# A change to a kernel

A Trainium2 kernel in raw Bass for eight cores. Each change is traced through the code before it is run; then its result is given, and at the end why.

## The inputs

From the reference program:

~~~python
D_MODEL = 1024
BATCH = 2
SEQ = 8192
DEPTH = 1
MEM_LEN = 256
EPS = 1e-6
LRU_WIDTH = 512
LRU_BLOCKS = 8
LRU_BLOCK = LRU_WIDTH // LRU_BLOCKS
CONV_WIDTH = 4
LRU_C = 8.0
MLA_HEADS = 8
QK_NOPE = 64
QK_ROPE = 32
QK_HEAD = QK_NOPE + QK_ROPE
V_DIM = 64
Q_LORA = 256
KV_LORA = 128
MLA_WIDTH = MLA_HEADS * V_DIM
ROPE_THETA = 10000.0
Q_BLOCK = 128
MIX_WIDTH = LRU_WIDTH + MLA_WIDTH
OFF_Y = LRU_WIDTH
OFF_CQ = 2 * LRU_WIDTH
OFF_CKV = OFF_CQ + Q_LORA
OFF_KR = OFF_CKV + KV_LORA
IN_COLS = OFF_KR + QK_ROPE
MEM_HEADS = 4
MEM_HEAD_DIM = 128
MEM_WIDTH = MEM_HEADS * MEM_HEAD_DIM
D_FF = 2816
FFN_CONV = 3
def setup_inputs(seed: int = 0) -> dict:
    key = jax.random.key(seed)
    ks = iter(jax.random.split(key, 40))
    f32 = jnp.float32
    def w(shape, fan_in):
        return jax.random.normal(next(ks), (DEPTH,) + shape, f32) * (fan_in ** -0.5)
    def gain(shape):
        return 1.0 + 0.05 * jax.random.normal(next(ks), (DEPTH,) + shape, f32)
    def bias(shape):
        return 0.01 * jax.random.normal(next(ks), (DEPTH,) + shape, f32)
    x = jax.random.normal(next(ks), (BATCH, SEQ, D_MODEL), f32)
    mem = jax.random.normal(next(ks), (BATCH, MEM_LEN, D_MODEL), f32)
    positions = jnp.broadcast_to(jnp.arange(SEQ, dtype=jnp.int32)[None, :], (BATCH, SEQ))
    u = jax.random.uniform(next(ks), (DEPTH, 2, LRU_WIDTH), f32, 0.9, 0.999)
    s = u ** (1.0 / LRU_C)
    lru_lambda = jnp.log(s) - jnp.log1p(-s)
    return {
        "x": x,
        "mem": mem,
        "positions": positions,
        "attn_norm": gain((D_MODEL,)),
        "w_in": w((D_MODEL, IN_COLS), D_MODEL),
        "lru_conv_w": w((2, CONV_WIDTH, LRU_WIDTH), CONV_WIDTH),
        "lru_conv_b": bias((2, LRU_WIDTH)),
        "lru_w_a": w((2, LRU_BLOCKS, LRU_BLOCK, LRU_BLOCK), LRU_BLOCK),
        "lru_b_a": bias((2, LRU_WIDTH)),
        "lru_w_i": w((2, LRU_BLOCKS, LRU_BLOCK, LRU_BLOCK), LRU_BLOCK),
        "lru_b_i": bias((2, LRU_WIDTH)),
        "lru_lambda": lru_lambda,
        "q_a_norm": gain((Q_LORA,)),
        "w_uq": w((Q_LORA, MLA_HEADS * QK_HEAD), Q_LORA),
        "kv_a_norm": gain((KV_LORA,)),
        "w_ukv": w((KV_LORA, MLA_HEADS * (QK_NOPE + V_DIM)), KV_LORA),
        "mla_q_norm": gain((QK_HEAD,)),
        "mla_k_norm": gain((QK_HEAD,)),
        "lru_out_norm": gain((LRU_WIDTH,)),
        "mla_out_norm": gain((MLA_WIDTH,)),
        "w_out": w((MIX_WIDTH, D_MODEL), MIX_WIDTH),
        "mem_attn_norm": gain((D_MODEL,)),
        "mem_norm": gain((D_MODEL,)),
        "w_mem_q": w((D_MODEL, MEM_WIDTH), D_MODEL),
        "w_mem_kv": w((D_MODEL, 2 * MEM_WIDTH), D_MODEL),
        "mem_q_norm": gain((MEM_HEAD_DIM,)),
        "mem_k_norm": gain((MEM_HEAD_DIM,)),
        "w_mem_o": w((MEM_WIDTH, D_MODEL), MEM_WIDTH),
        "ffn_norm": gain((D_MODEL,)),
        "w_up": w((D_MODEL, 2 * D_FF), D_MODEL),
        "ffn_conv_w": w((FFN_CONV, 2 * D_FF), FFN_CONV),
        "ffn_conv_b": bias((2 * D_FF,)),
        "w_down": w((D_FF, D_MODEL), D_FF),
    }
~~~

## The kernel

This version passes the check below. Parts that the changes do not touch are left out, as marked.

~~~python
import numpy as np
from contextlib import ExitStack
import concourse.bass as bass
import concourse.mybir as mybir
from concourse.bass_utils import run_bass_kernel_spmd
F32 = mybir.dt.float32
BF16 = mybir.dt.bfloat16
I32 = mybir.dt.int32
AF = mybir.ActivationFunctionType
ALU = mybir.AluOpType
EPS = 1e-6
D = 1024
# ... lines 13 to 20 left out
    def tick(self, *name):
        self.n += 1
        self.seen[name] = self.n
        return 1
# ... lines 25 to 28 left out
    def at(self, *name):
        return self.known[name] if self.known else 1
# ... lines 31 to 76 left out
def _write(CH, known, seen):
    NB = CH // 512
    NKEY = 4 * CH
    NKT = NKEY // 128
    NKB = NKEY // 512
    NOWN = CH + 2
    NTL = CH // 128
# ... lines 84 to 86 left out
        return nc.dram_tensor(name, list(shape), dt, kind="ExternalInput").ap()
# ... lines 88 to 107 left out
    with ExitStack() as st:
        ASZ = 53200
        arena = st.enter_context(nc.sbuf_tensor("arena", [128, ASZ], F32))
        psum = st.enter_context(nc.psum_tensor("psum", [128, 8 * 512], F32))
        ps = [psum[:, 512 * i:512 * (i + 1)] for i in range(8)]
        def sig(name):
            return Signal(st, nc, name, known, seen)
        regs = [[0, ASZ]]
# ... lines 116 to 124 left out
        def bf(n):
            m = (n + 1) // 2
            o = words(m)
            return arena[:, o:o + m].bitcast(BF16)[:, 0:n]
# ... lines 129 to 143 left out
        ONESF = f32(128)
# ... lines 145 to 151 left out
        NT_J = bf(D)
        NT_H = [bf(D) for _ in range(2)]
        NT_S = [f32(2) for _ in range(2)]
        POSB = [f32(512) for _ in range(2)]
        NB2 = CH // 512 + 2
        nt_end = regs[0][0]
# ... lines 158 to 165 left out
        CKVN = bf(NKEY)
        KT = [bf(NKEY)]
        kt0_end = regs[0][0]
# ... lines 169 to 176 left out
        CQN3 = bf(2 * NOWN).rearrange("p (c t) -> p c t", c=2)
        keep_end = regs[0][0]
# ... lines 179 to 200 left out
        regs[0][0] = xr_o
# ... lines 202 to 217 left out
        WQA4 = bf(2 * 8 * 128).rearrange("p (k h c) -> p k h c", k=2, h=8)
        WUKV = bf(1024)
        on_o = regs[0][0]
# ... lines 221 to 224 left out
        VV3 = [bf(NKT * 128).rearrange("p (t c) -> p t c", c=128)]
        ksq_o = regs[0][0]
        KSQ = bf(NKEY)
        kt1_o = regs[0][0]
# ... lines 229 to 231 left out
        for _ in range(2):
# ... lines 233 to 238 left out
        QAF, QE1, QE2 = (b.bitcast(F32) for b in (NT_J, NT_H[0], NT_H[1]))
        QRB = POSB[0]
        QDG = POSB[1]
# ... lines 242 to 261 left out
        WOM3 = bf(4 * D).rearrange("p (h d) -> p h d", h=4)
        regs[:] = [[kt0_end + 2 * NOWN, keep_end]]
        WOL3 = bf(4 * D).rearrange("p (c d) -> p c d", c=4)
        regs[:] = [[kt0_end, kt0_end + 2 * NOWN]]
        WMO3 = bf(4 * D).rearrange("p (h d) -> p h d", h=4)
        H1T3 = [NT_X[0], bf(8 * 512)]
        nx_o = nt_o + D
        H1T3[0] = arena[:, nx_o:nx_o + 2 * D].bitcast(BF16)
        H1T3 = [x.rearrange("p (k t) -> p k t", k=8) for x in H1T3]
        regs[:] = [[kt0_end + 2 * NOWN, keep_end]]
        DRB = [f32(512) for _ in range(2)]
        DRD = [f32(512) for _ in range(2)]
        posb_o = nt_end - 1024
        OMT3 = [arena[:, posb_o:posb_o + 1024], GBC]
        OMT3 = [x.bitcast(BF16).rearrange("p (h t) -> p h t", h=4) for x in OMT3]
        regs[:] = [[oc_o, oc_o + 1024]]
        DPT3 = [bf(1024).rearrange("p (m t) -> p m t", m=2) for _ in range(2)]
        DSQ = [SQO[:, 512 * i:512 * i + 512] for i in range(2)]
        regs[:] = [[kt1_o, qt_end]]
# ... lines 281 to 297 stand in the diff
        pp_in, gbc_in, wmkv_in, wuq_in, wukv_in = (sig(n) for n in ("pp_in", "gbc_in", "wmkv_in", "wuq_in", "wukv_in"))
        x_in = [sig("x_in%d" % i) for i in range(2)]
        pos_in = [sig("pos_in%d" % i) for i in range(1)]
        p_mm, p_out, p_act, stash, q_tab = (sig(n) for n in ("p_mm", "p_out", "p_act", "stash", "q_tab"))
# ... lines 302 to 314 left out
        qk, ex, pv, acc_out, o_rec, o_mul, side = (sig(n) for n in ("qk", "ex", "pv", "acc_out", "o_rec", "o_mul", "side"))
        bk_mm, bk_sq, bk_ss, rk, bv_mm, bq_mm, bq_w, bq_ss, bq_rb, bq_pow, bq_bc, hs_mm, hs_ex, ho_mm, ho_w = (
            sig(n) for n in ("bk_mm", "bk_sq", "bk_ss", "rk", "bv_mm", "bq_mm", "bq_w", "bq_ss", "bq_rb", "bq_pow", "bq_bc", "hs_mm", "hs_ex", "ho_mm", "ho_w"))
        on_sq, on_ss, on_g, rtok, rsum, tailr = (sig(n) for n in ("on_sq", "on_ss", "on_g", "rtok", "rsum", "tailr"))
        wol_in, wom_in, cl_mm, cm_mm, cm_add = (sig(n) for n in ("wol_in", "wom_in", "cl_mm", "cm_mm", "cm_add"))
# ... lines 320 to 330 left out
        KB = K1 + NB + 1
# ... lines 332 to 337 left out
        NL = len(wins)
# ... lines 339 to 378 left out
        nqb = len(qblocks)
        NP = CH // 1024
        NT_ALL = 8 * NP * NKT
        def side_steps(h):
            for kb in range(NKB):
                yield ("k", h, kb)
                yield ("kss", h, kb - 1) if kb else None
# ... lines 386 to 408 stand in the diff
                yield None
                yield ("ssh", h)
        def halo_steps(h):
            for j in range(hparts(h)):
                yield ("hq", h, j)
# ... lines 414 to 416 left out
            yield ("hx", h)
            yield None
            for j in range(hparts(h)):
                yield ("hp", h, j)
# ... lines 421 to 427 stand in the diff
                      13: [("mkd", 1), ("mks", 2), ("mk", 3)], 14: [("mkd", 2), ("mks", 3), ("mv", 0)], 15: [("mkd", 3), ("mv", 1)]}
            for kb in range(NKB):
                yield ("k", kb)
                if kb >= 2:
                    yield ("kss", kb - 2)
                yield from beside.get(kb, ())
            yield ("kss", NKB - 2)
            yield ("q", 0)
            yield ("kss", NKB - 1)
            yield ("rk",)
            yield from [("v", 0), ("qss", 0), ("v", 1), ("q", 1), ("qn", 0), ("v", 2), ("qss", 1), ("v", 3), ("q", 2), ("qn", 1), ("v", 4),
                        ("qss", 2), ("v", 5), ("q", 3), ("qn", 2), ("v", 6), ("qss", 3), ("v", 7), ("q", 4), ("qn", 3), ("qss", 4), ("qn", 4)]
        pre_list = list(pre_steps())
        pre_bank, pre_before = {}, {}
        for st_ in pre_list:
            if st_[0] in ("k", "v") or st_[0] == "q" and st_[1] < 3:
                n_ = len(pre_bank)
                pre_bank[st_] = n_ % 4
                pre_before[st_] = list(pre_bank)[n_ - 4] if n_ >= 4 else None
        pre_bank["q", 3], pre_bank["q", 4] = 6, 7
        def attention_steps():
            for h in range(8):
                ahead = list(side_steps(h + 1)) if h < 7 else last_side()
                if h == 0:
                    ahead = [None] * 5 + list(halo_steps(0)) + ahead
                for p in range(NP):
                    for t in range(NKT):
                        i = (h * NP + p) * NKT + t
                        Q = i // NKT
# ... lines 457 to 461 left out
                        if i >= 2:
                            yield ("pv", (i - 2) // (NP * NKT), i - 2)
                        if t == 1 and Q >= 1:
                            yield ("out", (Q - 1) // NP, Q - 1)
                        if Q >= 1 and t in (26, 30, 34, 38):
                            yield ("rec", (Q - 1) // NP, Q - 1, (t - 26) // 4)
                        if Q >= 1 and t == 41:
                            yield ("mul", (Q - 1) // NP, Q - 1)
                        if Q >= 1 and (Q - 1) // NP % 2 and t in (43, 45):
                            yield ("sq" if t == 43 else "ssq", (Q - 1) // NP, Q - 1)
                for u in ahead:
                    if u:
                        yield u
# ... lines 475 to 486 stand in the diff
                if 0 <= s < NU:
                    yield ("q", s)
                if s == -2 or 0 <= s + 1 < NTL:
                    yield ("cm", NTL if s == -2 else s + 1)
# ... lines 491 to 528 left out
            if st_[0] in ("t1", "t3"):
                cd_before["bank2", st_] = prev
                prev = st_
        side_bank = {}
        side_before = {}
# ... lines 534 to 549 stand in the diff
            else:
                pe.wait_ge(p_out.s, p_out.at("qn", nqb - 1))
        c_tiles = [(i * 128, 128) for i in range(NTL)] + [(CH, 2)]
        HS = 8 * NP * NKT - NP * NKT
        NW = len(WINS)
        E_ALL = 22 * NW
        def e_last(r):
            return (R0[r] + ROUNDS[r]) * NW - 1
        def e_steps():
            for r in range(NR + 1):
                downs = [("dn", r - 1, ti, half) for ti in range(NTL) for half in range(2)] if r else []
                ups = ROUNDS[r] * NW if r < NR else 0
# ... lines 562 to 600 left out
        def sp_program(sp):
# ... lines 602 to 616 left out
            sp.wait_ge(side.s, side.at("ssh", 7))
            sp.wait_ge(qk.s, qk.at(HS - 1))
            sp.wait_ge(pv.s, pv.at(HS - 1))
            for n, ti in enumerate([NTL] + list(range(NTL))):
                o0, rows = c_tiles[ti]
                if n >= 4:
                    sp.wait_ge(xt_in[n % 4].s, xt_in[n % 4].at(([NTL] + list(range(NTL)))[n - 4]))
                src = xo[o0:o0 + rows, :] if ti < NTL else xh[0:2, :]
                sp.dma_start(out=XT[ti][0:rows], in_=src).then_inc(xt_in[n % 4].s, xt_in[n % 4].tick16(ti))
            sp.dma_start(out=GB2, in_=gvec[1, :].partition_broadcast(128)).then_inc(gb2_in.s, gb2_in.tick16("g"))
            sp.wait_ge(qk.s, qk.at(8 * NP * NKT - 1))
# ... lines 628 to 633 left out
        def pool_program(pool):
# ... lines 635 to 641 left out
            pool.memset(ONESF, 1.0).then_inc(consts.s, consts.tick("all"))
            pool_stage_a(pool)
            end_of_stage(pool, 1)
            pool.memset(VV3[1][:, :, 64:128], 1.0).then_inc(b_init.s, b_init.tick("v", 1))
# ... lines 646 to 648 left out
            pool.memset(VV3[0][:, :, 64:128], 1.0).then_inc(b_init.s, b_init.tick("v", 0))
            pool.dma_start(out=WMQ3, in_=w_mq.rearrange("(k p) c -> p k c", p=128)).then_inc(wmq_in.s, wmq_in.tick16("w"))
            for h in range(1, 8):
                for qi in range(nqb - 1):
                    pool.wait_ge(side.s, side.at("qss", h, qi))
                    pool.tensor_tensor(out=RQ, in0=RQ, in1=NEGH[:, 0:4], op=ALU.pow).then_inc(bq_pow.s, bq_pow.tick(h, qi))
            pool.wait_ge(side.s, side.at("ssh", 7))
            pool.dma_start(out=WOL3, in_=w_out[0:512, :].rearrange("(c p) d -> p c d", p=128)).then_inc(wol_in.s, wol_in.tick16("w"))
            pool.dma_start(out=WOM3, in_=w_out[512:1024, :].rearrange("(h p) d -> p h d", p=128)).then_inc(wom_in.s, wom_in.tick16("w"))
            pool.wait_ge(cl_mm.s, cl_mm.at(NTL - 1, 1))
# ... lines 659 to 663 left out
            for r in range(NR):
# ... lines 665 to 671 left out
                pool.dma_start(out=WDNG3[r % 2][:, 0:gp, :], in_=w_dn[j0 * 128:(j0 + gp) * 128, :].rearrange("(j p) d -> p j d", p=128)).then_inc(
# ... lines 673 to 677 left out
        def pool_stage_a(pool):
# ... lines 679 to 687 left out
            for i in A_ITERS:
# ... lines 689 to 736 left out
                if i == KB - 2:
                    pool.wait_ge(pj_mm.s, pj_mm.at(KB - 1, 5))
                    for c2 in range(2):
                        pool.dma_start(out=WQA4[:, c2, :, 0:96], in_=w_uq[c2 * 128:(c2 + 1) * 128, :].rearrange("p (h c) -> p h c", h=8)).then_inc(
# ... lines 741 to 765 left out
        def pe_stage_a(pe):
# ... lines 767 to 790 left out
            for i in A_ITERS:
# ... lines 792 to 795 left out
                for u in norms(i):
# ... lines 797 to 809 left out
                    elif what == "ss":
                        n = blk(k)[3]
                        pe.wait_ge(xsq.s, xsq.at(k))
                        sq = XHSQ3 if k == KB - 1 else XSQ3
                        for kc in range(8):
                            ins = pe.matmul(bank[:, 0:n], lhsT=ONESB[:, 0:128], rhs=sq[:, kc, :], start=(kc == 0), stop=(kc == 7))
                    else:
                        pe.wait_ge(lo_sq.s, lo_sq.at(k))
                        lo, n, sq = (0, 2, HESQ3) if k == NL else (own_part(k)[0], wins[k][3], LOSQ3)
# ... lines 819 to 832 left out
        def pe_head0(pe):
            def bank_free(step):
                before = pre_before[step]
                if before:
                    what, n = before
                    done = p_act if what == "v" else p_out
                    pe.wait_ge(done.s, done.at("qb" if what == "q" else what, n))
            pe.wait_ge(ident.s, ident.at("id"))
            pe.wait_ge(wukv_in.s, wukv_in.at("w"))
            for step in pre_list:
                what = step[0]
                if what == "k":
                    c0 = step[1] * 512
                    bank_free(step)
                    pe.matmul(ps[pre_bank[step]], lhsT=WUKV[:, 0:128], rhs=CKVN[:, c0:c0 + 512], start=True, stop=True).then_inc(
                        p_mm.s, p_mm.tick(*step))
                elif what == "kss":
                    kb = step[1]
                    pe.wait_ge(p_act.s, p_act.at("k", kb))
                    pe.wait_ge(kt_rope.s, kt_rope.at("sq"))
# ... lines 853 to 862 left out
                elif what == "q":
                    qi = step[1]
                    q0, n = qblocks[qi]
# ... lines 866 to 914 left out
        def pe_stage_b(pe):
            for step in attention_steps():
                what, h = step[0], step[1]
                kt, vv3, qt = KT[h % 2], VV3[h % 2], QT[h % 2]
                if what == "qk":
                    i = step[2]
                    t, q0 = i % NKT, (i // NKT) % NP * 1024
                    if i == 0:
                        pe.wait_ge(p_out.s, p_out.at("qb", 2))
                        pe.wait_ge(p_act.s, p_act.at("v", NKT // 8 - 1))
                    elif i == NKT:
                        pe.wait_ge(p_out.s, p_out.at("qn", nqb - 1))
                    elif i % (NP * NKT) == 0:
                        pe.wait_ge(side.s, side.at("ho", h))
# ... lines 929 to 934 left out
                elif what == "pv":
                    i = step[2]
                    t, Q = i % NKT, i // NKT
                    if i == 0:
                        pe.wait_ge(b_init.s, b_init.at("v", 0))
                    if t == 0 and Q >= 1:
                        pe.wait_ge(acc_out.s, acc_out.at(Q - 1))
                    pe.wait_ge(ex.s, ex.at(i))
                    for half in range(2):
                        ins = pe.matmul(ps[4 + half], lhsT=vv3[:, t, :], rhs=PT[i % 4][:, 512 * half:512 * (half + 1)], start=(t == 0),
                                        stop=(t == NKT - 1))
                    ins.then_inc(pv.s, pv.tick(i))
                elif what == "k":
                    c0 = step[2] * 512
                    side_ready(pe, step)
                    pe.matmul(ps[6], lhsT=WUKV[:, h * 128:(h + 1) * 128], rhs=CKVN[:, c0:c0 + 512], start=True, stop=True).then_inc(
                        bk_mm.s, bk_mm.tick(h, step[2]))
                elif what == "kss":
                    kb = step[2]
                    side_ready(pe, step)
                    pe.wait_ge(bk_sq.s, bk_sq.at(h, kb))
                    for i in range(4):
                        t = kb * 4 + i
# ... lines 958 to 977 stand in the diff
                    side_ready(pe, step)
                    pe.wait_ge(bq_w.s, bq_w.at(h, qi, "sq"))
                    if qi == nqb - 1:
                        pe.matmul(ps[7][:, 0:n], lhsT=ONESB[0:96, 0:128], rhs=SQQ[0:96, 0:n], start=True, stop=True).then_inc(
                            bq_ss.s, bq_ss.tick(h, qi))
                    else:
                        for j in range(4):
# ... lines 985 to 1002 stand in the diff
                        ins.then_inc(hs_mm.s, hs_mm.tick(h))
                elif what == "hp":
# ... lines 1005 to 1024 stand in the diff
                    for j in range(8):
                        ins = pe.matmul(ps[7][:, j:j + 1], lhsT=SQO[:, j * 128:(j + 1) * 128], rhs=ONESB[:, 0:1], start=True, stop=True)
                    ins.then_inc(on_ss.s, on_ss.tick(step[2]))
                elif what == "ssh":
                    side_ready(pe, step)
                    pe.wait_ge(on_sq.s, on_sq.at("h", h))
                    pe.matmul(ps[7][0:2, 0:1], lhsT=SQH, rhs=ONESB[:, 0:1], start=True, stop=True).then_inc(on_ss.s, on_ss.tick("h", h))
        def pe_stage_d(pe):
            lastQ = 8 * NP - 1
            pe.wait_ge(wom_in.s, wom_in.at("w"))
            pe.wait_ge(wmq_in.s, wmq_in.at("w"))
            pe.wait_ge(ex.s, ex.at(8 * NP * NKT - 1))
            for b in (6, 7):
                pe.wait_ge(side.s, side.at(*last_in[b]))
            for step in cd_list:
                what = step[0]
                if what in ("cm", "o"):
                    ti = step[1]
                    o0, rows, b = tile(ti)
# ... lines 1044 to 1065 left out
                elif what in ("t1", "t3"):
                    ti = step[1]
                    rows = tile(ti)[1]
# ... lines 1069 to 1180 left out
        def act_stage_a(act):
# ... lines 1182 to 1194 left out
            for i in A_ITERS:
# ... lines 1196 to 1290 left out
                elif K1 <= k < KB:
                    n = blk(k)[3]
                    act.wait_ge(nrm_mm.s, nrm_mm.at(*(("kv", k - 1) if k == K1 else ("cq", k - 1))))
                    for c2 in range(2):
                        act.wait_ge(pj_out.s, pj_out.at(k, 4 + c2))
                        act.activation(out=CKSQ[:, c2 * 512:c2 * 512 + n], in_=CQ3[k % 2][:, c2, 0:n], func=AF.Square).then_inc(kvsq.s, kvsq.tick(k, c2))
# ... lines 1297 to 1302 left out
        def act_head0(act):
            for step in pre_list:
# ... lines 1305 to 1316 left out
                elif what == "q":
                    n = qblocks[i][1]
                    act.wait_ge(p_mm.s, p_mm.at("q", i))
                    if i >= 2:
                        act.wait_ge(p_mm.s, p_mm.at("qss", i - 2))
                    act.activation(out=SQO[0:96, 512 * (i % 2):512 * (i % 2) + n], in_=ps[pre_bank[step]][0:96, 0:n], func=AF.Square).then_inc(
                        p_act.s, p_act.tick("q", i))
                elif what == "qss":
                    n = qblocks[i][1]
                    act.wait_ge(p_mm.s, p_mm.at("qss", i))
                    if i >= 2:
                        act.wait_ge(p_out.s, p_out.at("qb", i - 2))
# ... lines 1329 to 1349 left out
        def act_stage_b(act):
            for step in attention_steps():
# ... lines 1352 to 1354 left out
                if what == "qk":
# ... lines 1356 to 1362 left out
                    act.activation(out=PT[i % 4], in_=psum[:, b:b + 1024], func=AF.Exp, scale=RK[h % 2][:, i % NKT:i % NKT + 1]).then_inc(
# ... lines 1364 to 1378 left out
        def act_stage_d(act):
# ... lines 1380 to 1403 left out
            for step in cd_list:
                what = step[0]
                if what == "end":
# ... lines 1407 to 1430 left out
                    if ti is not None:
                        rows = tile(ti)[1]
# ... lines 1433 to 1449 left out
                    if ti is not None:
                        rows = tile(ti)[1]
# ... lines 1452 to 1494 left out
            dve.tensor_scalar(out=LP[:, 20:40], in0=LP[:, 0:20], scalar1=-4.0, scalar2=None, op0=ALU.mult).then_inc(lp.s, lp.tick("half"))
# ... lines 1496 to 1507 left out
        def dve_stage_a(dve):
# ... lines 1509 to 1584 left out
            for i in A_ITERS:
# ... lines 1586 to 1602 left out
                elif K1 <= i < KB:
                    _, _, t0, n = blk(i)
                    dve.wait_ge(nrm_rb.s, nrm_rb.at("cq", i))
                    for c2 in range(2):
                        dve.scalar_tensor_tensor(out=CQN3[:, c2, t0:t0 + n], in0=CQ3[i % 2][:, c2, 0:n], scalar=ppc("gqa", c2), in1=KRB[:, 0:n],
                                                 op0=ALU.mult, op1=ALU.mult).then_inc(cqn.s, cqn.tick(i, c2))
# ... lines 1609 to 1671 left out
                if 0 <= i < NL:
                    kind, kw, t0, n = wins[i]
                    first = i == W0[kw]
# ... lines 1675 to 1721 left out
            dve.tensor_scalar(out=FC, in0=FS, scalar1=0.25, scalar2=None, op0=ALU.add).then_inc(rope.s, rope.tick("add", s))
# ... lines 1723 to 1739 left out
        def dve_head0(dve):
            r = slice(64, 96)
            dve.tensor_copy(out=KSQ[64:96, :], in_=KT[0][0:32, :]).then_inc(kt_rope.s, kt_rope.tick("sq"))
# ... lines 1743 to 1748 left out
            dve.wait_ge(kt_rope.s, kt_rope.at("sq"))
            for step in pre_list:
# ... lines 1751 to 1754 left out
                elif what == "kss" and i == NKB - 1:
                    dve.wait_ge(p_mm.s, p_mm.at("kss", i))
                    dve.tensor_scalar(out=RK[0], in0=ps[4][:, 0:NKT], scalar1=96.0 * EPS, scalar2=None, op0=ALU.add).then_inc(
# ... lines 1758 to 1771 left out
                elif what == "qn":
                    q0, n = qblocks[i]
                    rb, qt = POSB[i % 2], QT[0]
                    if i >= 1:
                        dve.wait_ge(p_out.s, p_out.at("qn", i - 1))
                    dve.wait_ge(bq_rb.s, bq_rb.at(0, i))
                    dve.tensor_tensor(out=QAF[:, 0:n], in0=ps[pre_bank["q", i]][:, 0:n], in1=rb[:, 0:n], op=ALU.mult).then_inc(
                        p_out.s, p_out.tick("qb", i))
                    dve.wait_ge(p_out.s, p_out.at("qb", i))
                    dve.tensor_scalar(out=qt[0:64, q0:q0 + n], in0=QAF[0:64, 0:n], scalar1=GQK[0:64], scalar2=None, op0=ALU.mult)
                    dve.tensor_tensor(out=QE1[r, 0:n], in0=QAF[r, 0:n], in1=TAB[r, q0:q0 + n], op=ALU.mult)
                    dve.tensor_tensor(out=QE2[r, 0:n], in0=QAF[96:128, 0:n], in1=TAB[96:128, q0:q0 + n], op=ALU.mult).then_inc(
                        bq_w.s, bq_w.tick(0, i, "e"))
                    dve.wait_ge(bq_w.s, bq_w.at(0, i, "e"))
                    dve.tensor_tensor(out=qt[r, q0:q0 + n], in0=QE1[r, 0:n], in1=QE2[r, 0:n], op=ALU.add).then_inc(
                        bq_w.s, bq_w.tick(0, i, "r"))
                    dve.wait_ge(bq_w.s, bq_w.at(0, i, "r"))
                    dve.tensor_copy(out=qt[96:128, q0:q0 + n], in_=qt[r, q0:q0 + n]).then_inc(p_out.s, p_out.tick("qn", i))
            dve.tensor_copy(out=KT[1][64:128, :], in_=KT[0][64:128, :]).then_inc(kt_rope.s, kt_rope.tick("copy"))
            dve.wait_ge(p_out.s, p_out.at("qn", nqb - 1))
        def dve_stage_b(dve):
            r = slice(64, 96)
            for step in attention_steps():
                what, h = step[0], step[1]
                kt, qt = KT[h % 2], QT[h % 2]
                if what == "out":
                    Q = step[2]
                    dve.wait_ge(pv.s, pv.at(Q * NKT + NKT - 1))
                    if Q >= 1:
                        dve.wait_ge(o_mul.s, o_mul.at(Q - 1))
                    dve.tensor_copy(out=OC, in_=psum[:, 2048:3072]).then_inc(acc_out.s, acc_out.tick(Q))
                elif what == "rec":
                    Q, c = step[2], slice(256 * step[3], 256 * step[3] + 256)
                    dve.wait_ge(acc_out.s, acc_out.at(Q))
                    dve.reciprocal(out=RB[0:64, c], in_=OC[64:128, c]).then_inc(o_rec.s, o_rec.tick(Q, step[3]))
                elif what == "mul":
                    Q = step[2]
                    q0, p0 = Q % NP * 1024, 64 * (h % 2)
                    dve.wait_ge(o_rec.s, o_rec.at(Q, 3))
                    dve.tensor_tensor(out=ON3[p0:p0 + 64, h // 2, q0:q0 + 1024], in0=OC[0:64], in1=RB[0:64], op=ALU.mult).then_inc(
                        o_mul.s, o_mul.tick(Q))
                elif what == "k":
                    c = slice(step[2] * 512, step[2] * 512 + 512)
                    dve.wait_ge(bk_mm.s, bk_mm.at(h, step[2]))
                    dve.tensor_copy(out=kt[0:64, c], in_=ps[6][0:64, :]).then_inc(side.s, side.tick(*step))
                    dve.wait_ge(side.s, side.at(*step))
                    dve.tensor_tensor(out=KSQ[0:64, c], in0=kt[0:64, c], in1=kt[0:64, c], op=ALU.mult).then_inc(bk_sq.s, bk_sq.tick(h, step[2]))
                elif what == "kss":
                    kb = step[2]
# ... lines 1821 to 1836 stand in the diff
                    qi = step[2]
# ... lines 1838 to 1844 stand in the diff
                        ins = dve.tensor_scalar(out=QDG[:, 128 * j:128 * j + 128], in0=IDF, scalar1=RQ[:, j:j + 1], scalar2=None, op0=ALU.mult)
                    ins.then_inc(bq_w.s, bq_w.tick(h, qi, "dg"))
                elif what == "qn":
                    qi = step[2]
                    q0, n = qblocks[qi]
                    if qi < nqb - 1:
                        dve.wait_ge(bq_bc.s, bq_bc.at(h, qi))
                        dve.tensor_tensor(out=QAF[:, 0:n], in0=QAF[:, 0:n], in1=ps[7][:, 0:n], op=ALU.mult).then_inc(side.s, side.tick("qb", h, qi))
                        dve.wait_ge(side.s, side.at("qb", h, qi))
                    else:
                        dve.wait_ge(bq_rb.s, bq_rb.at(h, qi))
                        dve.tensor_tensor(out=QAF[:, 0:n], in0=QAF[:, 0:n], in1=QRB[:, 0:n], op=ALU.mult).then_inc(bq_w.s, bq_w.tick(h, qi, "rb"))
                        dve.wait_ge(bq_w.s, bq_w.at(h, qi, "rb"))
                    dve.tensor_scalar(out=qt[0:64, q0:q0 + n], in0=QAF[0:64, 0:n], scalar1=GQK[0:64], scalar2=None, op0=ALU.mult)
                    dve.tensor_tensor(out=QE1[r, 0:n], in0=QAF[r, 0:n], in1=TAB[r, q0:q0 + n], op=ALU.mult)
                    dve.tensor_tensor(out=QE2[r, 0:n], in0=QAF[96:128, 0:n], in1=TAB[96:128, q0:q0 + n], op=ALU.mult).then_inc(
                        bq_w.s, bq_w.tick(h, qi, "e"))
                    dve.wait_ge(bq_w.s, bq_w.at(h, qi, "e"))
                    dve.tensor_tensor(out=qt[r, q0:q0 + n], in0=QE1[r, 0:n], in1=QE2[r, 0:n], op=ALU.add).then_inc(
                        bq_w.s, bq_w.tick(h, qi, "r"))
                    dve.wait_ge(bq_w.s, bq_w.at(h, qi, "r"))
                    done = ("qss" if qi == nqb - 1 else "qn", h, qi)
                    dve.tensor_copy(out=qt[96:128, q0:q0 + n], in_=qt[r, q0:q0 + n]).then_inc(side.s, side.tick(*done))
                    dve.wait_ge(side.s, side.at(*done))
                elif what == "hs":
                    dve.wait_ge(hs_mm.s, hs_mm.at(h))
                    dve.wait_ge(rk.s, rk.at(h))
                    for q in range(2):
                        ins = dve.tensor_tensor(out=PHS.rearrange("p (t q) -> p t q", q=2)[:, :, q],
                                                in0=ps[7][:, 0:2 * NKT].rearrange("p (t q) -> p t q", q=2)[:, :, q], in1=RK[h % 2], op=ALU.mult)
                    ins.then_inc(side.s, side.tick("hq", h, 0))
                elif what == "ho":
                    p0 = 64 * (h % 2)
                    dve.wait_ge(ho_mm.s, ho_mm.at(h))
                    dve.tensor_copy(out=OCH, in_=ps[6][:, 0:2]).then_inc(side.s, side.tick("hp", h, 0))
                    dve.wait_ge(side.s, side.at("hp", h, 0))
                    dve.reciprocal(out=OCR[0:64], in_=OCH[64:128]).then_inc(ho_w.s, ho_w.tick(h))
# ... lines 1882 to 1895 stand in the diff
                        dve.wait_ge(on_ss.s, on_ss.at(Q - 1 if Q % NP else Q - NP - 1))
                    squares(dve, h // 2, Q)
                elif what == "ssq":
                    Q = step[2]
                    token_sums(dve, h // 2, Q, ps[7], side, step)
                elif what == "sqh":
# ... lines 1902 to 1904 left out
                    dve.wait_ge(side.s, side.at("ho", h))
# ... lines 1906 to 1908 left out
                elif what == "ssh":
                    dve.wait_ge(on_ss.s, on_ss.at("h", h))
                    s2 = SST[0:2, NTL:NTL + 1]
                    if h == 1:
                        dve.tensor_copy(out=s2, in_=ps[7][0:2, 0:1]).then_inc(side.s, side.tick(*step))
                    else:
                        dve.wait_ge(side.s, side.at("ssh", h - 2))
                        dve.tensor_tensor(out=s2, in0=s2, in1=ps[7][0:2, 0:1], op=ALU.add).then_inc(side.s, side.tick(*step))
        def squares(dve, c, Q):
            on = ON3[:, c, Q % NP * 1024:Q % NP * 1024 + 1024]
            dve.wait_ge(o_mul.s, o_mul.at(Q))
            dve.tensor_tensor(out=SQO, in0=on, in1=on, op=ALU.mult).then_inc(on_sq.s, on_sq.tick(Q))
            dve.wait_ge(on_sq.s, on_sq.at(Q))
            dve.tensor_scalar(out=on, in0=on, scalar1=ppc("gmla", c), scalar2=None, op0=ALU.mult).then_inc(on_g.s, on_g.tick(Q))
        def token_sums(dve, c, Q, bank, done, key):
            p0 = Q % NP * 8
            dve.wait_ge(on_ss.s, on_ss.at(Q))
            if c == 0:
                dve.tensor_copy(out=SST[:, p0:p0 + 8], in_=bank[:, 0:8]).then_inc(done.s, done.tick(*key))
            else:
                dve.wait_ge(side.s, side.at("ssq", 2 * c - 1, Q - 2 * NP))
                dve.tensor_tensor(out=SST[:, p0:p0 + 8], in0=SST[:, p0:p0 + 8], in1=bank[:, 0:8], op=ALU.add).then_inc(done.s, done.tick(*key))
        def dve_stage_d(dve):
            lastQ = 8 * NP - 1
            def scaled(ti, rs, root, out, gb, ready):
                rows = tile(ti)[1]
# ... lines 1935 to 1937 left out
            for step in cd_list:
# ... lines 1939 to 1944 left out
                elif what == "lastsq":
                    dve.wait_ge(on_ss.s, on_ss.at(lastQ - 1)) if NP > 1 else None
# ... lines 1947 to 1949 left out
                elif what == "end":
# ... lines 1951 to 1977 left out
                    if cm is not None:
                        rows = tile(cm)[1]
                        part = "halo" if cm == NTL else "first" if cm < NTL - 8 else "last"
                        dve.wait_ge(rtok.s, rtok.at(part))
                        for half in range(2):
                            x = XT[cm][0:rows, half * 512:(half + 1) * 512]
                            dve.wait_ge(side.s, side.at("cl", 7, cm, half))
# ... lines 1985 to 1987 left out
                    if ti is not None:
                        o0, rows, b = tile(ti)
# ... lines 1990 to 1993 left out
                        dve.tensor_copy(out=out, in_=ps[2].bitcast(BF16).rearrange("p (k t) -> p k t", k=8)[:, :, 0:rows]).then_inc(
# ... lines 1995 to 2003 left out
                    if o is not None:
                        rows = tile(o)[1]
                        for half in range(2):
                            x = XT[o][0:rows, half * 512:(half + 1) * 512]
                            dve.wait_ge(dm_mm.s, dm_mm.at(o, half))
                            dve.tensor_tensor(out=x, in0=x, in1=ps[half][0:rows, :], op=ALU.add).then_inc(d_add.s, d_add.tick(o, half))
# ... lines 2010 to 2015 left out
        def dve_stage_e(dve):
            def gate(r, jj, w, it):
# ... lines 2018 to 2022 left out
                dve.tensor_tensor(out=ACTT3[r % 2][:, jj, t0:t0 + n], in0=ECG[it % 3][:, 0:n], in1=ECU[it % 3][:, 0:n], op=ALU.mult).then_inc(
# ... lines 2024 to 2070 left out
def _cols(v, rows=128):
# ... lines 2072 to 2124 left out
        for ct in range(4):
# ... lines 2126 to 2176 left out
    B, SEQ, _ = inputs["x"].shape
    CH = SEQ // 4
    if CH not in _NC_CACHE:
# ... lines 2180 to 2188 left out
~~~

## The check

Each version is built for the chip and then run in the instruction-level simulator with its race detector on. The run must end, and the outputs must be finite and agree with the reference within bounds. A version can fail by a data race, a semaphore race, a deadlock, NaN or inf, wrong values, a read of memory that it has not written, or a refusal by the build. The simulator fills memory that was never written with NaN and refuses most reads of bytes that still belong to an earlier tile.

## Change 1, to the kernel above

~~~diff
--- before.py
+++ after.py
@@ -281,17 +281,15 @@
         HNT3 = bf(8 * NOWN).rearrange("p (k t) -> p k t", k=8)
         GB2 = f32(D)
         GB3 = f32(D)
-        ROUNDS = [4, 4, 4, 4, 4, 2]
-        GP = 4
+        ROUNDS = [5, 5, 5, 5, 2]
+        GP = 5
         NR = len(ROUNDS)
         R0 = [sum(ROUNDS[:r]) for r in range(NR)]
         regs[:] = [[on_o, on_o + 2 * NOWN]]
         WUP4 = [bf(8 * 2 * 128).rearrange("p (k s c) -> p k s c", k=8, s=2) for _ in range(3)]
-        regs[:] = [[kt0_end, keep_end], [kt1_o + 4 * NOWN, ASZ], [keep_end, on_o]]
-        ACTT3 = [bf(GP * CH).rearrange("p (j t) -> p j t", j=GP)]
-        WDNG3 = [bf(GP * D).rearrange("p (j d) -> p j d", j=GP)]
-        ACTT3.append(bf(GP * CH).rearrange("p (j t) -> p j t", j=GP))
-        WDNG3.append(bf(GP * D).rearrange("p (j d) -> p j d", j=GP))
+        regs[:] = [[kt0_end, keep_end], [kt1_o + 4 * NOWN, ASZ], [keep_end, on_o], [nt_end - 2564, nt_end]]
+        ACTT3 = [bf(GP * CH).rearrange("p (j t) -> p j t", j=GP) for _ in range(2)]
+        WDNG3 = [bf(GP * D).rearrange("p (j d) -> p j d", j=GP) for _ in range(2)]
         ECG = [NT_X[0][:, 0:512], NT_X[0][:, 512:1024], GBC[:, 0:512]]
         ECU = [NT_X[1][:, 0:512], NT_X[1][:, 512:1024], GBC[:, 512:1024]]
         stage_end = sig("stage_end")
@@ -386,23 +384,24 @@
             yield None
             yield ("kss", h, NKB - 1)
             yield ("rk", h)
-            for vb in range(NKT // 8):
-                yield ("v", h, vb)
-                if h > 1:
-                    yield None
-            for qi in range(nqb):
-                yield ("q", h, qi)
-                if qi < nqb - 1:
-                    yield from [None] * (3 if h > 1 else 2)
-                    yield ("qss", h, qi)
-                    yield from [None] * (3 if h > 1 else 2)
-                    yield ("qb", h, qi)
-                    yield None
-                    yield ("qn", h, qi)
-                else:
-                    yield None
-                    yield ("qss", h, qi)
-                    yield ("qn", h, qi)
+            for qi in range(nqb - 1):
+                for c2 in range(2):
+                    yield ("q", h, qi, c2)
+                for part in range(2):
+                    yield ("v", h, 2 * qi, part)
+                yield None
+                yield ("qss", h, qi)
+                for part in range(2):
+                    yield ("v", h, 2 * qi + 1, part)
+                yield None
+                for part in range(2):
+                    yield ("qb", h, qi, part)
+                yield ("qn", h, qi)
+            for c2 in range(2):
+                yield ("q", h, nqb - 1, c2)
+            yield None
+            yield ("qss", h, nqb - 1)
+            yield ("qn", h, nqb - 1)
             yield from halo_steps(h)
             if h % 2:
                 yield ("sqh", h)
@@ -421,7 +420,7 @@
             yield None
             yield ("ho", h)
         def hparts(h):
-            return 8 if h else 4
+            return 4 if h == 0 else 6 if h == 1 else 14
         def pre_steps():
             beside = {0: [("mn", 0), ("mn", 1)], 3: [("mh", 0)], 5: [("mh", 1)], 6: [("mt", 0)], 8: [("mt", 1)],
                       10: [("mk", 0)], 11: [("mks", 0), ("mk", 1)], 12: [("mkd", 0), ("mks", 1), ("mk", 2)],
@@ -475,12 +474,11 @@
             for i in (NT_ALL - 2, NT_ALL - 1):
                 yield ("pv", 7, i)
         def last_side():
-            order = [(NTL, 0), (NTL, 1)] + [(ti, half) for ti in range(NTL) for half in range(2)]
-            room = 2 * NKT * NP // 2
+            order = [(ti, half, part) for ti in [NTL] + list(range(NTL)) for half in range(2) for part in range(2)]
             steps = [None] * (NP * NKT)
             first = NKT // 4
-            for n, (ti, half) in enumerate(order):
-                steps[first + n * (NP * NKT - first - 2) // len(order)] = ("cl", 7, ti, half)
+            for n, step in enumerate(order):
+                steps[first + n * (NP * NKT - first - 2) // len(order)] = ("cl", 7) + step
             return steps
         def cd_steps():
             for s in range(-2, NU + 7):
@@ -534,16 +532,18 @@
         last_in = {6: None, 7: None}
         for step in attention_steps():
             what = step[0]
-            if what in ("k", "q") or (what == "hp" and step[2] == 0) or (what == "v" and step[2] % 2 == 0):
+            if what in ("q", "v", "qb", "cl") and step[-1]:
+                continue
+            if what in ("k", "q") or (what == "hp" and step[2] == 0) or (what == "v" and step[2] % 2):
                 side_bank[step] = 6
             elif what in ("cl", "ssq", "ssh"):
                 side_bank[step] = 6 + (what != "cl" or step[3])
-            elif what in ("kss", "qss", "qb") or (what == "hq" and step[2] == 0) or what == "v":
+            elif what in ("kss", "qss", "qb", "v") or (what == "hq" and step[2] == 0):
                 side_bank[step] = 7
             else:
                 continue
             side_before[step] = last_in[side_bank[step]]
-            last_in[side_bank[step]] = step
+            last_in[side_bank[step]] = step[:-1] if what in ("q", "v", "qb", "cl") else step
         def side_ready(pe, step):
             if side_before[step]:
                 pe.wait_ge(side.s, side.at(*side_before[step]))
@@ -958,20 +958,23 @@
                         ins = pe.matmul(ps[7][:, i:i + 1], lhsT=KSQ[0:96, t * 128:(t + 1) * 128], rhs=ONESB[0:96, 0:1], start=True, stop=True)
                     ins.then_inc(bk_ss.s, bk_ss.tick(h, kb))
                 elif what == "v":
-                    vb = step[2]
-                    side_ready(pe, step)
-                    for i in range(8):
+                    _, _, vb, part = step
+                    if part == 0:
+                        side_ready(pe, step)
+                    for i in range(4 * part, 4 * part + 4):
                         t = vb * 8 + i
-                        ins = pe.matmul(ps[side_bank[step]][:, i * 64:(i + 1) * 64], lhsT=CKVN[:, t * 128:(t + 1) * 128],
+                        ins = pe.matmul(ps[7 - vb % 2][:, i * 64:(i + 1) * 64], lhsT=CKVN[:, t * 128:(t + 1) * 128],
                                         rhs=WUKV[:, h * 128 + 64:h * 128 + 128], start=True, stop=True)
-                    ins.then_inc(bv_mm.s, bv_mm.tick(h, vb))
+                    if part:
+                        ins.then_inc(bv_mm.s, bv_mm.tick(h, vb))
                 elif what == "q":
-                    qi = step[2]
+                    _, _, qi, c2 = step
                     q0, n = qblocks[qi]
-                    side_ready(pe, step)
-                    for c2 in range(2):
-                        ins = pe.matmul(ps[6][:, 0:n], lhsT=WQA4[:, c2, h, :], rhs=CQN3[:, c2, q0:q0 + n], start=(c2 == 0), stop=(c2 == 1))
-                    ins.then_inc(bq_mm.s, bq_mm.tick(h, qi))
+                    if c2 == 0:
+                        side_ready(pe, step)
+                    ins = pe.matmul(ps[6][:, 0:n], lhsT=WQA4[:, c2, h, :], rhs=CQN3[:, c2, q0:q0 + n], start=(c2 == 0), stop=(c2 == 1))
+                    if c2:
+                        ins.then_inc(bq_mm.s, bq_mm.tick(h, qi))
                 elif what == "qss":
                     qi = step[2]
                     n = qblocks[qi][1]
@@ -985,18 +988,20 @@
                             ins = pe.matmul(ps[7][:, j:j + 1], lhsT=SQQ[0:96, j * 128:(j + 1) * 128], rhs=ONESB[0:96, 0:1], start=True, stop=True)
                         ins.then_inc(bq_ss.s, bq_ss.tick(h, qi))
                 elif what == "qb":
-                    qi = step[2]
-                    side_ready(pe, step)
-                    pe.wait_ge(bq_w.s, bq_w.at(h, qi, "dg"))
-                    pe.matmul(ps[7], lhsT=ONESF, rhs=QDG, start=True, stop=True).then_inc(bq_bc.s, bq_bc.tick(h, qi))
+                    _, _, qi, part = step
+                    if part == 0:
+                        side_ready(pe, step)
+                        pe.wait_ge(bq_w.s, bq_w.at(h, qi, "dg"))
+                    ins = pe.matmul(ps[7][:, 256 * part:256 * part + 256], lhsT=ONESF, rhs=QDG[:, 256 * part:256 * part + 256], start=True, stop=True)
+                    if part:
+                        ins.then_inc(bq_bc.s, bq_bc.tick(h, qi))
                 elif what == "hq":
                     if step[2] == 0:
                         side_ready(pe, step)
                         if h:
                             pe.wait_ge(side.s, side.at("qss", h, nqb - 1))
                             pe.wait_ge(kt_rope.s, kt_rope.at("copy"))
-                    HB = NKT // hparts(h)
-                    for t in range(step[2] * HB, (step[2] + 1) * HB):
+                    for t in range(step[2] * NKT // hparts(h), (step[2] + 1) * NKT // hparts(h)):
                         ins = pe.matmul(ps[7][:, 2 * t:2 * t + 2], lhsT=kt[:, t * 128:(t + 1) * 128], rhs=qt[:, CH:CH + 2],
                                         start=True, stop=True)
                     if step[2] == hparts(h) - 1:
@@ -1005,20 +1010,21 @@
                     if step[2] == 0:
                         side_ready(pe, step)
                         pe.wait_ge(hs_ex.s, hs_ex.at(h))
-                    HB = NKT // hparts(h)
-                    for t in range(step[2] * HB, (step[2] + 1) * HB):
+                    for t in range(step[2] * NKT // hparts(h), (step[2] + 1) * NKT // hparts(h)):
                         ins = pe.matmul(ps[6][:, 0:2], lhsT=vv3[:, t, :], rhs=PH[:, 2 * t:2 * t + 2], start=(t == 0), stop=(t == NKT - 1))
                     if step[2] == hparts(h) - 1:
                         ins.then_inc(ho_mm.s, ho_mm.tick(h))
                 elif what == "cl":
-                    _, _, ti, half = step
+                    _, _, ti, half, part = step
                     o0, rows = c_tiles[ti]
-                    pe.wait_ge(wol_in.s, wol_in.at("w"))
-                    side_ready(pe, step)
-                    for ct in range(4):
-                        ins = pe.matmul(ps[side_bank[step]][0:rows, :], lhsT=MIXL3[:, ct, o0:o0 + rows], rhs=WOL3[:, ct, half * 512:(half + 1) * 512],
+                    if part == 0:
+                        pe.wait_ge(wol_in.s, wol_in.at("w"))
+                        side_ready(pe, step)
+                    for ct in (2 * part, 2 * part + 1):
+                        ins = pe.matmul(ps[6 + half][0:rows, :], lhsT=MIXL3[:, ct, o0:o0 + rows], rhs=WOL3[:, ct, half * 512:(half + 1) * 512],
                                         start=(ct == 0), stop=(ct == 3))
-                    ins.then_inc(cl_mm.s, cl_mm.tick(ti, half))
+                    if part:
+                        ins.then_inc(cl_mm.s, cl_mm.tick(ti, half))
                 elif what == "ssq":
                     side_ready(pe, step)
                     pe.wait_ge(on_sq.s, on_sq.at(step[2]))
@@ -1821,16 +1827,16 @@
                     dve.wait_ge(bk_ss.s, bk_ss.at(h, kb))
                     dve.tensor_scalar(out=RK[h % 2][:, 4 * kb:4 * kb + 4], in0=ps[7][:, 0:4], scalar1=96.0 * EPS, scalar2=None,
                                       op0=ALU.add).then_inc(side.s, side.tick(*step))
-                elif what == "v":
+                elif what == "v" and step[3]:
                     vb = step[2]
                     dve.wait_ge(bv_mm.s, bv_mm.at(h, vb))
-                    dve.tensor_copy(out=VV3[h % 2][:, vb * 8:(vb + 1) * 8, 0:64], in_=ps[side_bank[step]].rearrange("p (t c) -> p t c", c=64)).then_inc(
-                        side.s, side.tick(*step))
-                elif what == "q":
+                    dve.tensor_copy(out=VV3[h % 2][:, vb * 8:(vb + 1) * 8, 0:64], in_=ps[7 - vb % 2].rearrange("p (t c) -> p t c", c=64)).then_inc(
+                        side.s, side.tick("v", h, vb))
+                elif what == "q" and step[3]:
                     n = qblocks[step[2]][1]
                     dve.wait_ge(bq_mm.s, bq_mm.at(h, step[2]))
-                    dve.tensor_copy(out=QAF[:, 0:n], in_=ps[6][:, 0:n]).then_inc(side.s, side.tick(*step))
-                    dve.wait_ge(side.s, side.at(*step))
+                    dve.tensor_copy(out=QAF[:, 0:n], in_=ps[6][:, 0:n]).then_inc(side.s, side.tick("q", h, step[2]))
+                    dve.wait_ge(side.s, side.at("q", h, step[2]))
                     dve.tensor_tensor(out=SQQ[0:96, 0:n], in0=QAF[0:96, 0:n], in1=QAF[0:96, 0:n], op=ALU.mult).then_inc(
                         bq_w.s, bq_w.tick(h, step[2], "sq"))
                 elif what == "qss" and step[2] < nqb - 1:
@@ -1838,7 +1844,7 @@
                     dve.wait_ge(bq_ss.s, bq_ss.at(h, qi))
                     dve.tensor_scalar(out=RQ, in0=ps[7][:, 0:4], scalar1=1.0 / 96, scalar2=EPS, op0=ALU.mult, op1=ALU.add).then_inc(
                         side.s, side.tick(*step))
-                elif what == "qb":
+                elif what == "qb" and step[3] == 0:
                     qi = step[2]
                     dve.wait_ge(bq_pow.s, bq_pow.at(h, qi))
                     for j in range(4):
@@ -1882,14 +1888,14 @@
                     dve.wait_ge(ho_w.s, ho_w.at(h))
                     dve.tensor_tensor(out=ON3[p0:p0 + 64, h // 2, CH:CH + 2], in0=OCH[0:64], in1=OCR[0:64], op=ALU.mult).then_inc(
                         side.s, side.tick(*step))
-                elif what == "cl":
-                    _, _, ti, half = step
+                elif what == "cl" and step[4]:
+                    _, _, ti, half, _ = step
                     rows = c_tiles[ti][1]
                     x = XT[ti][0:rows, half * 512:(half + 1) * 512]
                     n = 0 if ti == NTL else ti + 1
                     dve.wait_ge(xt_in[n % 4].s, xt_in[n % 4].at(ti))
                     dve.wait_ge(cl_mm.s, cl_mm.at(ti, half))
-                    dve.tensor_tensor(out=x, in0=x, in1=ps[side_bank[step]][0:rows, :], op=ALU.add).then_inc(side.s, side.tick(*step))
+                    dve.tensor_tensor(out=x, in0=x, in1=ps[6 + half][0:rows, :], op=ALU.add).then_inc(side.s, side.tick("cl", 7, ti, half))
                 elif what == "sq":
                     Q = step[2]
                     if Q > NP:
~~~

### Trace

1. The diff, in order.
 - Arena: `ROUNDS` becomes [5, 5, 5, 5, 2] and `GP` 5. `ACTT3`/`WDNG3` grow, and a free range `[nt_end - 2564, nt_end]` is added.
 - `side_steps`: q, v and qb are split in two parts and interleaved per qi (banks 6 and 7).
 - `hparts`: 4, 6 or 14.
 - `last_side`: `cl` is split in two parts.
 - Bank bookkeeping: `side_bank`, `side_before`, `last_in`.
 - PE: bodies for v, q, qb, hq, hp and cl follow the parts. Semaphores bv_mm, bq_mm, bq_bc and cl_mm are ticked at the second part.
 - DVE: v, q and cl act on the second part, qb on part 0. `side` names drop the part.

2. Sizes: CH = 2048, NKT = 64, NKB = 16, NP = 2, NTL = 16, and the `qblocks` code treats four full blocks and a last one of 2, so nqb = 5.
 - The rounds sum to 22, which matches `E_ALL = 22 * NW`.
 - `ACTT3` takes 5120 words each and `WDNG3` 2560 each.
 - The new range is NT_J 512 + NT_H 1024 + NT_S 4 + POSB 1024 = 2564 words, so it covers exactly those buffers and holds one WDNG.
 - Is a stage D reader of POSB (`OMT3[0]`) still live when WDNG arrives? Pool's lines before the round loop and its waits are left out. In the old layout WDNG already shared ranges with stage D buffers. This cannot be settled from the printed lines, and no fault is shown.

3. Does every part pair name its release correctly?
 - For ("q",h,qi,0), `last_in` stores ("q",h,qi), and DVE ticks `side.tick("q", h, step[2])`.
 - v is ticked as ("v",h,vb), cl as ("cl",7,ti,half), and qb as ("qb",h,qi) inside DVE's `qn`.
 - Stage D's `side.at("cl", 7, cm, half)` and `side.at(*last_in[b])` match these names. Names close.

4. Banks.
 - An even v is given 7 by `"v"` in the third branch, an odd v is given 6, and PE writes `ps[7 - vb % 2]`, which agrees.
 - For cl, `6 + (what != "cl" or step[3])` gives 6 + half, equal to `ps[6 + half]`.
 - The q accumulation (start at c2 = 0, stop at c2 = 1) sits in bank 6. Only qk (score banks) and pv (banks 4 and 5) come between. The Trainium skill's PSUM page says `first_mm` clears one bank's bits, so the partial sum stays.
 - The two qb halves each start and stop on disjoint columns, so nothing accumulates across them. Closed.

5. Chain for one qi. On bank 7: v(2qi) waits for the previous bank 7 user, qss waits for v(2qi), qb waits for qss. On bank 6: v(2qi+1) waits for q(qi), and q(qi+1) waits for v(2qi+1). DVE meets v, qss, qb and qn in this order, so within the side list alone each release precedes its waiter. QDG is rewritten only after `qn` of the former qi waited on bq_bc. Closed for the list alone.

6. Another bank 7 user is not in the side list: `ssq`, yielded at t == 45 when `(Q - 1) // NP % 2`. Where does it fall against the new list?
 - Odd heads h meet it at local trip 64 + 45 = 109, even heads from 2 on at local trip 45.
 - For h >= 1 `ahead` is `list(side_steps(h + 1))` with no prefix.

7. Indices of `side_steps(3)`, consumed during head 2.
 - The sixteen k/kss pairs (the first with None) take 0 to 31; None 32, kss 33, rk 34.
 - For qi = 0: q 35 and 36, v0 37 and 38, None 39, qss 40, v1 41 and 42, None 43, qb 44 and 45, qn 46.
 - The lines that consume `ahead`, five of them after `Q = i // NKT`, are left out. The list is 126 long if the three left-out halo lines each yield once, against 128 trips, which fits one entry per trip. They stand before the `pv` line.

8. The former list gives a check on that pace.
 - For an even side head, 35 + 16 (v and None) + 44 (four q groups of 11) + 4 put hq at 99 to 106, followed by the three left-out halo lines, where `hs` must lie.
 - The `ssq` at trip 109 had `last_in[7]` = ("hq",h,0), released by DVE only at `hs`. Since that version passes, the list had reached `hs` by trip 109.
 - So consumption lags a trip number by at most about two. One entry per trip with no lag is the plain fit; it puts entry 45 at trip 45.

9. Head 2, trip 45: Q = 4, Q - 1 = 3, 3 // 2 = 1, so `("ssq", 1, 3)` is yielded after entry 45 (`("qb", 3, 0, 1)`) and before entry 46 (`("qn", 3, 0)`).
 - At entry 44 the table set `last_in[7]` to ("qb", 3, 0). Part 1 is skipped by `continue`. Hence `side_before[("ssq", 1, 3)]` is ("qb", 3, 0).
 - PE at ssq executes `side_ready(pe, step)`, a wait on `side.at("qb", 3, 0)`, before the matmuls that tick `on_ss.tick(step[2])`.
 - DVE at ssq executes `token_sums`, whose first act is `dve.wait_ge(on_ss.s, on_ss.at(Q))` with Q = 3.
 - The tick for ("qb", 3, 0) is in DVE's `qn`: `side.tick("qb", h, qi)`, after ssq in DVE's program.
 - PE therefore waits for a DVE instruction behind the DVE wait that only PE can satisfy. The cycle does not depend on timing.

10. Does a lag of one trip help? Trip 45 would then follow entry 44, with qb part 0 issued and part 1 not; `last_in[7]` is the same and the cycle remains. A lag of two would leave qss as the last bank 7 user, already released, and escape. That is the only open alternative from step 8. In the old order trip 45 lay among v entries, where DVE ticked the copy at once, so the clash is new.

11. Remaining places.
 - Odd heads, trip 109: hq now takes 88 to 101, `hs` falls within 102 to 104, and hp takes 107 to 120. `ssq` uses bank 7 after `hs` while hp accumulates in bank 6, so it closes.
 - The 14 halo parts: (j + 1) * 64 // 14 ends at 64, with no gap since each end is the next start.
 - Head 7: odd, so its ssq at trip 109 may fall among `cl` entries in bank 7. Starting at 16, entry n sits at 16 + n * 110 // 68. n = 57 sits at 108 and n = 58 at 109. n = 57 is tile index 57 // 4 = 14 in the order, half 0, part 1; n = 58 is half 1, part 0. At trip 109 a bank 7 cl group has opened and its part 1 (n = 59, at 111) is still to come. PE's ssq waits for a `cl` release that DVE makes only at part 1, later in both programs. This is a second cycle of the same kind.

12. Ranking: the `ssq` between `qb` and `qn` in head 2 is met first and holds on every schedule if the list is consumed one entry per trip; the split `cl` repeats it in head 7, at trip 109. The arena growth stays unproven either way. The forecast is that PE and DVE wait on each other for ever.

Verdict before the run: it deadlocks (chance of passing: 9 in 100).

### Result

The version deadlocked.

~~~text
DeadlockException: Deadlock detected!
simulate(): machine quiescent with 5 timeline(s) still parked — deadlock:
  Core 0: DVE waits for PE, PE waits for DVE.
  Core 0: DVE is stuck at I-25406 (EventSemaphore, just before kernel.py:1933): s_on_ss (Sem200) is 2 and must be >= 3. PE I-5849 (Matmult, kernel.py:1032) would add 1, but comes 9 instructions after I-5840, where PE is stuck; 9 more instructions would add to it.
  Core 0: PE is stuck at I-5840 (EventSemaphore, just before kernel.py:1032): s_side (Sem183) is 163 and must be >= 165. DVE I-25407 (TensorCopy, kernel.py:1933) would add 1, but comes 1 instruction after I-25406, where DVE is stuck; 311 more instructions would add to it.
  Core 0: PL is stuck at I-724 (EventSemaphore, just before kernel.py:654): s_side (Sem183) is 163 and must be >= 169. DVE I-25407 (TensorCopy, kernel.py:1933) would add 1, but comes 1 instruction after I-25406, where DVE is stuck; 311 more instructions would add to it.
  Core 0: ACT is stuck at I-18857 (EventSemaphore, just before kernel.py:1369): s_qk (Sem177) is 302 and must be >= 303. PE I-5852 (Matmult, kernel.py:932) would add 1, but comes 12 instructions after I-5840, where PE is stuck; 721 more instructions would add to it.
  Core 0: SP is stuck at I-65 (EventSemaphore, just before kernel.py:625): s_side (Sem183) is 163 and must be >= 440. DVE I-25407 (TensorCopy, kernel.py:1933) would add 1, but comes 1 instruction after I-25406, where DVE is stuck; 311 more instructions would add to it.
~~~

## Trying a fix

Step 9: DVE line 1933 lacks `on_ss` count 3, while PE needs `side` 165, tick ("qb", 3, 0), behind `ssq`'s own 164. Step 11's head 7 clash remains too. `ssq` needs a trip with bank 7 closed; 48 also serves trip 112.

~~~diff
--- before.py
+++ after.py
@@ -467,5 +467,5 @@
                         if Q >= 1 and t == 41:
                             yield ("mul", (Q - 1) // NP, Q - 1)
-                        if Q >= 1 and (Q - 1) // NP % 2 and t in (43, 45):
+                        if Q >= 1 and (Q - 1) // NP % 2 and t in (43, 48):
                             yield ("sq" if t == 43 else "ssq", (Q - 1) // NP, Q - 1)
                 for u in ahead:
~~~

The stall shows entry 44 or 45 as last consumed, so trip 48 likely follows entry 47 or 48: after `qn`, before v at 49. In head 7, trip 112 lies between `cl` part 1 at 111 and the next bank 7 opening at 116; in other odd heads `hs` has passed. The main risk is now the widened stage E range over POSB and NT_H, whose waits are left out, and which the deadlock hid. Chance of passing: 69 in 100.

The patched version passed the check.

The patched version passed, which confirms that moving `ssq` removes the deadlock; it was not run on a chip. The patch cures the fault by order alone: no wait is added or loosened. It gives up little: `ssq` comes three trips later, so `SQO` is held longer. Protection remains positional; yielding `ssq` from the side lists would mend it too. That both fixed trips were unsafe was not tested separately. The head 7 clash that the try counts on is certain only if `ahead` is consumed with no lag, and the pace assumed for `ahead` rests on left-out lines.

## Why change 1 failed

The deciding rule, that each engine runs its own stream and meets the others only through semaphores, is in the Trainium skill's overview.

The kernel before the change yielded `qb` as one step, but its protection here was position: by the printed order, trip 45 lay among v entries, whose copies DVE releases at once.

A chip would hang too; not run.

The trace in hindsight. The trace's forecast was right. One step is too wide: step 6 says that `ahead` is `list(side_steps(h + 1))` for h >= 1, but head 7 takes `last_side()`, as step 11 then uses; the forecast does not rest on it. Step 9 decided it.

Steps 8 and 10 rested on the left-out lines that consume `ahead`. The `qk` count of 302 places the cycle at head 2's trip 45, and a lag of two would have left the `qss` release as the one to wait for, so that lag is out. A lag of one stays open, since the patched version is safe with it and without it.

Step 11 is too sure of its second cycle. It holds only with no lag: with a lag of one, entry 108, a bank 6 step, is the last consumed before `ssq` at trip 109, and bank 7 is not yet open. No run reached it: the failing version stopped in head 2, and the patched version no longer has `ssq` there.

Step 2's arena doubt is settled only for the simulator, as the patched version keeps the same arena.

To carry over. When a step that holds a shared PSUM bank is split or moved in an interleaved schedule, list every other user of that bank that is yielded from elsewhere at a fixed trip. Check that no such user lands between the opening of a group and the step in which the other engine releases it, if that engine must wait for the user's result before it can make the release.
